# A change to a kernel

A Trainium2 kernel in Tile. Each change is traced through the code before it is run; then its result is given, and at the end why.

## The reference

~~~python
import math
import jax, jax.numpy as jnp
from jax import lax
import numpy as np
D_MODEL = 1024
BATCH = 1
SEQ = 512
DEPTH = 2
DEC_BATCH = 8
DEC_SEQ = 4
PAST_LEN = 4096
PAGE_SIZE = 128
N_RET_HEADS = 4
HD_QK = 128
HD_V = 256
D_RET_QK = N_RET_HEADS * HD_QK
D_RET_V = N_RET_HEADS * HD_V
D_CONV = 1024
CONV_W = 3
D_FF = 2816
CHUNK = 128
ROPE_BASE = 10000.0
NORM_EPS = 1e-6
N_NORMS = 6
IN_SIZES = (D_RET_QK, D_RET_QK, D_RET_V, D_RET_V, D_CONV, D_CONV, D_CONV, 2 * D_MODEL)
N_IN = sum(IN_SIZES)
kernel_name = "retention_shortconv_gated_hybrid_step"
def rmsnorm(x, g):
    xf = x.astype(jnp.float32)
    y = xf * lax.rsqrt(jnp.mean(xf * xf, axis=-1, keepdims=True) + NORM_EPS)
    return (y * g.astype(jnp.float32)).astype(x.dtype)
def head_rmsnorm(x):
    xf = x.astype(jnp.float32)
    return (xf * lax.rsqrt(jnp.mean(xf * xf, axis=-1, keepdims=True) + NORM_EPS)).astype(x.dtype)
def swiglu(x, w_up, w_down):
    gate, up = jnp.split(x @ w_up, 2, axis=-1)
    return (jax.nn.silu(gate) * up) @ w_down
def rotary(x, pos):
    d = x.shape[-1]
    half = d // 2
    inv_freq = ROPE_BASE ** (-(jnp.arange(half, dtype=jnp.float32) * 2.0 / d))
    ang = pos.astype(jnp.float32)[:, None] * inv_freq[None, :]
    cos = jnp.cos(ang)[None, :, None, :]
    sin = jnp.sin(ang)[None, :, None, :]
    xf = x.astype(jnp.float32)
    x1, x2 = xf[..., :half], xf[..., half:]
    return jnp.concatenate([x1 * cos - x2 * sin, x2 * cos + x1 * sin], axis=-1).astype(x.dtype)
def log_gammas():
    gam = 1.0 - jnp.exp(jnp.linspace(math.log(1.0 / 32), math.log(1.0 / 512), N_RET_HEADS, dtype=jnp.float32))
    return jnp.log(gam)
def retention(q, k, v, s0):
    B, T, H, _ = q.shape
    C = math.gcd(T, CHUNK)
    n = T // C
    lg = log_gammas()
    idx = jnp.arange(C, dtype=jnp.float32)
    diff = idx[:, None] - idx[None, :]
    dmat = jnp.where(diff[None] >= 0, jnp.exp(jnp.maximum(diff, 0.0)[None] * lg[:, None, None]), 0.0)
    xi = jnp.exp((idx[:, None] + 1.0) * lg[None, :])[None, :, :, None]
    zeta = jnp.exp((C - 1.0 - idx)[:, None] * lg[None, :])[None, :, :, None]
    g_chunk = jnp.exp(C * lg)[None, :, None, None]
    def to_chunks(t):
        return t.astype(jnp.float32).reshape(B, n, C, H, t.shape[-1]).transpose(1, 0, 2, 3, 4)
    def step(s, blk):
        qc, kc, vc = blk
        scores = jnp.einsum('bihd,bjhd->bhij', qc, kc) * dmat[None]
        inner = jnp.einsum('bhij,bjhe->bihe', scores, vc)
        cross = jnp.einsum('bihd,bhde->bihe', qc, s) * xi
        s_new = g_chunk * s + jnp.einsum('bjhd,bjhe->bhde', kc * zeta, vc)
        return s_new, inner + cross
    s_fin, o = lax.scan(step, s0.astype(jnp.float32), (to_chunks(q), to_chunks(k), to_chunks(v)))
    o = o.transpose(1, 0, 2, 3, 4).reshape(B, T, H, HD_V)
    return o.astype(v.dtype), s_fin.astype(s0.dtype)
def short_conv(a, buf, w):
    T = a.shape[1]
    full = jnp.concatenate([buf.astype(a.dtype), a], axis=1)
    z = sum(w[i] * full[:, i:i + T] for i in range(CONV_W))
    return z, full[:, -(CONV_W - 1):]
def mixer(u, pos, s0, buf0, w_in, conv_w, w_ret_out, w_conv_out, w_o):
    B, T, _ = u.shape
    proj = u @ w_in
    cuts = [int(c) for c in np.cumsum(IN_SIZES)[:-1]]
    q, k, v, g, bg, cg, xc, gates = jnp.split(proj, cuts, axis=-1)
    q = rotary(q.reshape(B, T, N_RET_HEADS, HD_QK), pos)
    k = rotary(k.reshape(B, T, N_RET_HEADS, HD_QK), pos) * (HD_QK ** -0.5)
    v = v.reshape(B, T, N_RET_HEADS, HD_V)
    o, s_new = retention(q, k, v, s0)
    o = head_rmsnorm(o).reshape(B, T, D_RET_V)
    o_ret = (jax.nn.silu(g) * o) @ w_ret_out
    z, buf_new = short_conv(cg * xc, buf0, conv_w)
    o_conv = (bg * z) @ w_conv_out
    gate_r, gate_c = jnp.split(jax.nn.sigmoid(gates), 2, axis=-1)
    merged = gate_r * o_ret + gate_c * o_conv
    return merged @ w_o, s_new, buf_new
def layer(x, pos, s0, buf0, norms, w_ffn1_up, w_ffn1_down, w_in, conv_w, w_ret_out, w_conv_out, w_o,
          w_ffn2_up, w_ffn2_down):
    h = x + 0.5 * rmsnorm(swiglu(rmsnorm(x, norms[0]), w_ffn1_up, w_ffn1_down), norms[1])
    m, s_new, buf_new = mixer(rmsnorm(h, norms[2]), pos, s0, buf0, w_in, conv_w, w_ret_out, w_conv_out, w_o)
    h = h + rmsnorm(m, norms[3])
    h = h + 0.5 * rmsnorm(swiglu(rmsnorm(h, norms[4]), w_ffn2_up, w_ffn2_down), norms[5])
    return h, s_new, buf_new
def setup_inputs(seed: int = 0) -> dict:
    key = jax.random.key(seed)
    ks = jax.random.split(key, 16)
    f32 = jnp.float32
    def nrm(k, shape, scale):
        return jax.random.normal(k, shape, f32) * scale
    return {
        "x_prompt": nrm(ks[0], (BATCH, SEQ, D_MODEL), 1.0),
        "x_sample": nrm(ks[1], (DEC_BATCH, DEC_SEQ, D_MODEL), 1.0),
        "state_ret": nrm(ks[2], (DEPTH, DEC_BATCH, N_RET_HEADS, HD_QK, HD_V), 1.0),
        "state_conv": nrm(ks[3], (DEPTH, DEC_BATCH, CONV_W - 1, D_CONV), 0.5),
        "norms": 1.0 + nrm(ks[4], (DEPTH, N_NORMS, D_MODEL), 0.05),
        "w_ffn1_up": nrm(ks[5], (DEPTH, D_MODEL, 2 * D_FF), D_MODEL ** -0.5),
        "w_ffn1_down": nrm(ks[6], (DEPTH, D_FF, D_MODEL), D_FF ** -0.5),
        "w_in": nrm(ks[7], (DEPTH, D_MODEL, N_IN), D_MODEL ** -0.5),
        "conv_w": nrm(ks[8], (DEPTH, CONV_W, D_CONV), CONV_W ** -0.5),
        "w_ret_out": nrm(ks[9], (DEPTH, D_RET_V, D_MODEL), D_RET_V ** -0.5),
        "w_conv_out": nrm(ks[10], (DEPTH, D_CONV, D_MODEL), D_CONV ** -0.5),
        "w_o": nrm(ks[11], (DEPTH, D_MODEL, D_MODEL), D_MODEL ** -0.5),
        "w_ffn2_up": nrm(ks[12], (DEPTH, D_MODEL, 2 * D_FF), D_MODEL ** -0.5),
        "w_ffn2_down": nrm(ks[13], (DEPTH, D_FF, D_MODEL), D_FF ** -0.5),
    }
def reference(x_prompt, x_sample, state_ret, state_conv, norms, w_ffn1_up, w_ffn1_down, w_in, conv_w,
              w_ret_out, w_conv_out, w_o, w_ffn2_up, w_ffn2_down):
    pos_p = jnp.arange(SEQ, dtype=jnp.int32)
    pos_s = PAST_LEN + jnp.arange(DEC_SEQ, dtype=jnp.int32)
    yp, ys = x_prompt, x_sample
    sp_list, bp_list, ss_list, bs_list = [], [], [], []
    for l in range(DEPTH):
        params = (norms[l], w_ffn1_up[l], w_ffn1_down[l], w_in[l], conv_w[l], w_ret_out[l], w_conv_out[l],
                  w_o[l], w_ffn2_up[l], w_ffn2_down[l])
        s0_p = jnp.zeros((BATCH, N_RET_HEADS, HD_QK, HD_V), x_prompt.dtype)
        b0_p = jnp.zeros((BATCH, CONV_W - 1, D_CONV), x_prompt.dtype)
        yp, sp, bp = layer(yp, pos_p, s0_p, b0_p, *params)
        ys, ss, bs = layer(ys, pos_s, state_ret[l], state_conv[l], *params)
        sp_list.append(sp); bp_list.append(bp); ss_list.append(ss); bs_list.append(bs)
    ret_state_prompt = jnp.stack(sp_list)
    conv_state_prompt = jnp.stack(bp_list)
    ret_state_sample = jnp.stack(ss_list)
    conv_state_sample = jnp.stack(bs_list)
    return (yp, ys, ret_state_prompt, conv_state_prompt, ret_state_sample, conv_state_sample)
_drawn_inputs = setup_inputs
def setup_inputs(seed=0):
    import zlib
    import numpy as np
    out = dict(_drawn_inputs(seed))
    spreads = {}
    factors = {}
    for name, (base, spread) in spreads.items():
        noise = np.random.default_rng([zlib.crc32(name.encode()), seed]).standard_normal(out[name].shape)
        drawn = base * np.exp(spread * noise) if base else spread * noise
        out[name] = __import__('jax').numpy.asarray(drawn.astype(out[name].dtype))
    for name, factor in factors.items():
        out[name] = (out[name] * factor).astype(out[name].dtype)
    return out
~~~

## The kernel

This version passes the check below. Parts that the changes do not touch are left out, as marked.

~~~python
import math
from contextlib import ExitStack
import numpy as np
import concourse.bass as bass
import concourse.tile as tile
from concourse import mybir
F32 = mybir.dt.float32
F32R = mybir.dt.float32r
AF = mybir.ActivationFunctionType
ALU = mybir.AluOpType
DM = 1024
SEQ = 512
DEPTH = 2
NB = 8
TS = 4
NS = NB * TS
NT = SEQ + NS
HALF = NT // 2
# ... lines 19 to 21 left out
DV = 256
DFF = 2816
P = 128
KT = DM // P
FT = DFF // P
PARTS = [(0, 8), (8, 15), (15, 22)]
# ... lines 28 to 42 stand in the diff
    return np.log(gam.astype(np.float64)).astype(np.float32)
def f32exp(x):
    return np.exp(x.astype(np.float32).astype(np.float64)).astype(np.float32)
def constant_table():
    c = np.zeros((P, C_END), np.float32)
    half = DQK // 2
# ... lines 49 to 52 left out
    c[:half, C_COS:C_COS + NT] = cos
    c[half:, C_COS:C_COS + NT] = cos
    c[:half, C_SIN:C_SIN + NT] = sin
    c[half:, C_SIN:C_SIN + NT] = -sin
    lg = log_gammas()
    idx = np.arange(P, dtype=np.float32)
    for h in range(NH):
        c[:, C_XI + h * P:C_XI + (h + 1) * P] = f32exp((idx + 1) * lg[h])[None, :]
        diff = idx[None, :] - idx[:, None]
        c[:, C_DM + h * P:C_DM + (h + 1) * P] = np.where(diff >= 0, f32exp(np.maximum(diff, 0) * lg[h]), 0)
        c[:, C_ZETA + h] = f32exp((P - 1 - idx) * lg[h])
        c[:, C_ZS + h * TS:C_ZS + (h + 1) * TS] = f32exp((TS - 1 - idx[:TS]) * lg[h])[None, :]
        row, col = np.arange(P) % NS, np.arange(NS)
        d = (col[None, :] % TS - row[:, None] % TS).astype(np.float32)
# ... lines 67 to 73 stand in the diff
    for b in range(NB):
        c[:, C_MB + b] = (np.arange(P) % NS) // TS == b
    c[:, C_NEG] = -((np.arange(P) // NS) % 2)
    return c
class Job:
    def __init__(self, w, mv, evac, before=None, after=None):
        self.w, self.mv, self.evac, self.before, self.after = w, mv, evac, before, after
class Trunk:
    def __init__(self, ctx, tc, a):
        self.tc, self.nc, self.a = tc, tc.nc, a
        self.cp = ctx.enter_context(tc.tile_pool(name="const", bufs=1))
        self.up = ctx.enter_context(tc.tile_pool(name="act", bufs=U_BUFS))
        self.tp = ctx.enter_context(tc.tile_pool(name="tmp", bufs=T_BUFS))
        self.wp = ctx.enter_context(tc.tile_pool(name="wts", bufs=1))
        self.pp = ctx.enter_context(tc.tile_pool(name="psum", bufs=1, space=bass.MemoryType.PSUM))
        self.uid = 0
        self.jobs = []
        self.n_loaded = self.n_prepped = 0
        self.raw, self.hl = {}, {}
        self.side = []
        self.clock = self.side_at = 0.0
    def name(self, s):
        self.uid += 1
        return f"{s}_{self.uid}"
    def u(self, s, dt=F32, shape=None):
        return self.up.tile(shape or [P, NT], dt, tag="u", name=self.name(s))
# ... lines 100 to 108 stand in the diff
        return slice(half * HALF, (half + 1) * HALF)
    def load(self, upto):
        while self.n_loaded < min(upto, len(self.jobs)):
            w = self.jobs[self.n_loaded].w
            n = w.shape[1]
            r = self.wp.tile([P, 1024], F32, tag="raw", bufs=RAW_BUFS, name=self.name("raw"))
# ... lines 115 to 121 stand in the diff
            r, n = self.raw.pop(i)
# ... lines 123 to 129 stand in the diff
    def mm(self, ps, w, x, start, stop):
        self.nc.tensor.matmul(out=ps[:, :HALF], lhsT=w, rhs=x, start=start, stop=stop)
    def step(self, i, k, nk, mv, banks):
        hi, lo = self.hl[i]
        ks = slice(k * P, (k + 1) * P)
        xh, xl = mv
        for half, ps in banks:
            self.mm(ps, hi[:, ks], xh[:, self.hs(half)], k == 0, False)
            self.mm(ps, hi[:, ks], xl[:, self.hs(half)], False, False)
        for half, ps in banks:
            self.mm(ps, lo[:, ks], xh[:, self.hs(half)], False, k == nk - 1)
        self.clock += 3 * len(banks) * 0.1157
    def run(self, i):
        j = self.jobs[i]
        self.prep(i + 1 + LOOK)
        if j.before:
            j.before()
        mv = j.mv()
        banks = [(0, self.ps()), (1, self.ps())]
        for k, m in enumerate(mv):
# ... lines 150 to 163 stand in the diff
            return
# ... lines 165 to 180 stand in the diff
        nc.scalar.activation(out=q, in_=y, func=AF.Square)
        nc.vector.scalar_tensor_tensor(out=q, in0=ps[:, :HALF], scalar=-0.5 / d, in1=q, op0=ALU.mult, op1=ALU.mult)
        nc.vector.scalar_tensor_tensor(out=out[:, self.hs(half)], in0=q, scalar=1.5, in1=y, op0=ALU.add, op1=ALU.mult)
    def split(self, hi, lo, x, sl):
        self.nc.scalar.activation(out=hi[:, sl], in_=x[:, sl], func=AF.Copy)
# ... lines 186 to 196 stand in the diff
        up, down = a["w_up"], a["w_down"]
        jobs = []
        ph["y"] = {}
        for pi, (p0, p1) in enumerate(PARTS):
            hh = {}
            def pair(i, hh=hh):
                st = {}
                def mv():
                    return list(zip(ph["xh"], ph["xl"]))
# ... lines 206 to 222 stand in the diff
            def dn(m, pi=pi, p0=p0, p1=p1, hh=hh):
                last = pi == len(PARTS) - 1
                def mv():
                    return [hh[i] for i in range(p0, p1)]
                def ev(half, ps):
                    s = self.hs(half)
                    if pi == 0:
                        if half == 0:
                            ph["y"][m] = self.u("y")
                        nc.scalar.activation(out=ph["y"][m][:, s], in_=ps[:, :HALF], func=AF.Copy)
                    else:
                        y = ph["y"][m][:, s]
                        nc.vector.tensor_tensor(out=y, in0=ps[:, :HALF], in1=y, op=ALU.add)
                        if last:
                            self.y_stats(ph, m, half)
                return Job(down[l, n, m, :, p0 * P:p1 * P], mv, ev)
            jobs += [dn(m) for m in range(KT)]
        return jobs
# ... lines 241 to 247 stand in the diff
        w = a["w_in"]
        jobs = []
        ret, rhl, bz, bzhl, rm, mhl = {}, {}, {}, {}, {}, {}
        ph["y"] = {}
        ph["ret"] = ret
        def mv():
            return list(zip(ph["xh"], ph["xl"]))
        def rot(half, ps, dst, s):
            sl = self.hs(half)
            t = self.t("rot")
            d = dst[:, sl]
            cr, sr = ph["cosr"], ph["sinr"]
            nc.vector.scalar_tensor_tensor(out=d, in0=ps[:, :HALF], scalar=s, in1=cr[:, sl], op0=ALU.mult, op1=ALU.mult)
            for o, i in ((slice(64, 128), slice(0, 64)), (slice(0, 64), slice(64, 128))):
                nc.vector.scalar_tensor_tensor(out=t[o, :], in0=ps[i, :HALF], scalar=s, in1=sr[i, sl],
                                               op0=ALU.mult, op1=ALU.mult)
            nc.vector.tensor_tensor(out=d, in0=d, in1=t, op=ALU.add)
        def head(h):
            st = {"h": h, "v": {}, "sg": {}}
            def ev_q(half, ps):
                if half == 0:
                    st["q"] = self.u("q")
                rot(half, ps, st["q"], 1.0)
            def ev_k(half, ps):
                if half == 0:
                    st["k"] = self.u("k")
                rot(half, ps, st["k"], QK_SCALE)
            def ev_v(e):
                def ev(half, ps):
                    if half == 0:
                        st["v"][e] = self.u("v")
# ... lines 279 to 296 left out
        def conv(f):
            st = {}
            def ev_cg(half, ps):
                t = st[half] = self.t("cg")
                nc.vector.tensor_tensor(out=t, in0=ps[:, :HALF], in1=ph["r2"][:, self.hs(half)], op=ALU.mult)
            def ev_xc(half, ps):
                if half == 0:
                    A = st["A"] = self.u("A")
                    S = st["S"] = self.tp.tile([P, NB, 6], F32, tag="as", bufs=2, name=self.name("as"))
                    nc.gpsimd.memset(A[:, 0:2], 0.0)
                    nc.gpsimd.tensor_copy(S[:, :, 0:2], ph["sc"][:, f])
                A, S = st["A"], st["S"]
# ... lines 309 to 312 left out
                if half == 1:
# ... lines 314 to 317 left out
                    cw = [self.cw[:, (l * 3 + i) * KT + f:(l * 3 + i) * KT + f + 1] for i in range(3)]
# ... lines 319 to 327 left out
            def ev_bg(half, ps):
                s = self.hs(half)
                t = self.t("bg")
                nc.vector.tensor_tensor(out=t, in0=ps[:, :HALF], in1=ph["r"][:, s], op=ALU.mult)
                nc.vector.tensor_tensor(out=st["z"][:, s], in0=st["z"][:, s], in1=t, op=ALU.mult)
                if half == 1:
                    bz[f] = st["z"]
                    if f >= 3:
                        split_bz(f)
            return [Job(w[l, I_CG + f], mv, ev_cg), Job(w[l, I_XC + f], mv, ev_xc), Job(w[l, I_BG + f], mv, ev_bg)]
        def split_bz(f):
            bzhl[f] = (self.u("bh", F32R), self.u("bl", F32R))
            self.split(*bzhl[f], bz.pop(f), slice(0, NT))
        def split_ret(f):
            rhl[f] = (self.u("rh", F32R), self.u("rl", F32R))
            self.split(*rhl[f], ret.pop(f), slice(0, NT))
        def out_pair(m, wi, wo, hl, last):
            st = {}
            def ev_gate(half, ps):
                if half == 0:
                    st["g"] = self.u("gate")
                s = self.hs(half)
                g = st["g"][:, s]
                nc.vector.tensor_tensor(out=g, in0=ps[:, :HALF], in1=ph["r"][:, s], op=ALU.mult)
                nc.scalar.activation(out=g, in_=g, func=AF.Sigmoid)
            def ev_out(half, ps):
                s = self.hs(half)
                g = st["g"][:, s]
                nc.vector.tensor_tensor(out=g, in0=ps[:, :HALF], in1=g, op=ALU.mult)
# ... lines 357 to 367 stand in the diff
                split_ret(f)
# ... lines 369 to 374 stand in the diff
                    ph["y"][m] = self.u("y")
                nc.scalar.activation(out=ph["y"][m][:, self.hs(half)], in_=ps[:, :HALF], func=AF.Copy)
                self.y_stats(ph, m, half)
            return Job(a["w_o"][l, m], lambda: [mhl[f] for f in range(KT)], ev)
        def out_states():
# ... lines 380 to 387 stand in the diff
        jobs[first].before = ready_ret
        first = len(jobs)
        for f in range(3, KT):
            jobs += conv(f)
        jobs[first].before = ready_conv
# ... lines 393 to 403 stand in the diff
    def mix_tables(self, ph, half):
        nc, s = self.nc, self.hs(half)
# ... lines 406 to 412 stand in the diff
        q, k, v, sg = st["q"], st["k"], st["v"], st["sg"]
        ident = self.c(C_ID, P)
        gam4 = float(self.g_sample[h])
        gamc = float(self.g_chunk[h])
        S = slice(SEQ, NT)
# ... lines 418 to 420 left out
        def every_b(at):
            return self.c(at, TS).unsqueeze(1).to_broadcast([P, NB, TS])
        kz, qx = self.tp.tile([P, NS], F32, tag="s", bufs=4, name=self.name("kz")), None
        nc.vector.tensor_tensor(out=bj(kz), in0=bj(k[:, S]), in1=every_b(C_ZS + h * TS), op=ALU.mult)
# ... lines 425 to 428 left out
        nc.vector.tensor_tensor(out=k4[:, :, 1], in0=kb, in1=k4[:, :, 0].bitcast(F32), op=ALU.subtract)
        for e in range(2):
# ... lines 431 to 433 left out
            nc.vector.tensor_tensor(out=v4[:, 1], in0=vb, in1=v4[:, 0].bitcast(F32), op=ALU.subtract)
        kr = self.u("kr")
        nc.vector.tensor_copy(kr[:, 0:128].rearrange("p (i t) -> p i t", i=4), k[:, S].unsqueeze(1).to_broadcast([P, 4, NS]))
        qx = self.tp.tile([P, NS], F32, tag="s", bufs=4, name=self.name("qx"))
        nc.vector.tensor_tensor(out=bj(qx), in0=bj(q[:, S]), in1=every_b(C_XI + h * P), op=ALU.mult)
        qm = self.qm.rearrange("p (b c) -> p b c", c=P + TS)
        nc.vector.tensor_copy(qm[:, :, 0:TS], bj(qx))
        nc.vector.tensor_tensor(out=qm[:, :, NS:NS + TS], in0=bj(qx), in1=qm[:, :, 0:TS].bitcast(F32), op=ALU.subtract)
# ... lines 442 to 444 left out
        def split_state(g):
            hi, lo = d["hl", g] = self.u("s0h", F32R, [P, 2, DV]), self.u("s0l", F32R, [P, 2, DV])
# ... lines 447 to 450 left out
        def s_transposes():
# ... lines 452 to 464 left out
        def s_scores():
# ... lines 466 to 476 left out
        def s_group(g):
            px, py = self.misc(), self.misc()
            hi, lo = d.pop(("hl", g))
            n = 0
            for b in range(2):
                lhsT = self.qm[:, (2 * g + b) * P:(2 * g + b + 1) * P]
                for x in (hi, lo):
                    nc.tensor.matmul(out=px[:, :DV], lhsT=lhsT, rhs=x[:, b], start=n == 0, stop=n == 3 and g != 0)
                    n += 1
            if g == 0:
                nc.tensor.matmul(out=px[:, :DV], lhsT=self.l1, rhs=d["v4"][:, :DV], start=False, stop=True)
            for b in range(2):
                nc.tensor.matmul(out=py[:, b * DV:(b + 1) * DV], lhsT=d["kb", g // 2][:, (2 * g + b) % 4],
                                 rhs=d["v4"][:, :DV], start=True, stop=True)
            self.clock += 0.7
            oc = d["oc"][:64, :DV]
            if g == 0:
                nc.scalar.activation(out=oc, in_=px[:64, :DV], func=AF.Copy)
            else:
                nc.vector.tensor_tensor(out=oc, in0=px[:64, :DV], in1=oc, op=ALU.add)
            s0 = d.pop(("s0", g))
            flat = s0.rearrange("p b e -> p (b e)")
            nc.vector.scalar_tensor_tensor(out=flat, in0=flat, scalar=gam4, in1=py, op0=ALU.mult, op1=ALU.add)
            nc.gpsimd.dma_start(out=a["ret_s"][l, 2 * g:2 * g + 2, h].rearrange("b d e -> d b e"), in_=s0)
            if g + 2 < 4:
                load_state(g + 2)
            if g + 1 < 4:
                split_state(g + 1)
            if g == 1:
                k_masks(1)
        def p_tk():
# ... lines 508 to 513 left out
        def p_tv(i):
            ps = self.misc()
            for c in range(2):
                for e in range(2):
                    at = (2 * i + c) * P
                    nc.tensor.transpose(ps[:, (2 * c + e) * P:(2 * c + e + 1) * P], v[e][:, at:at + P], ident)
            self.clock += 0.44
            d["vn", i] = self.u("vn")
            nc.scalar.activation(out=d["vn", i][:, :SEQ], in_=ps, func=AF.Copy)
        def p_scores():
# ... lines 524 to 536 left out
        def vn(c, e0, e1):
            at = (c % 2) * DV
# ... lines 539 to 541 left out
        def p_states(i):
            ps = self.misc()
            for c in (2 * i, 2 * i + 1):
                nc.tensor.matmul(out=ps[:, (c % 2) * DV:(c % 2 + 1) * DV], lhsT=d["kn"][:, c * P:(c + 1) * P],
                                 rhs=vn(c, 0, DV), start=True, stop=True)
            self.clock += 0.87
            d["S", i] = self.u("S")
            for c in (2 * i, 2 * i + 1):
                u = ps[:, (c % 2) * DV:(c % 2 + 1) * DV]
                if c == 0:
                    nc.vector.tensor_copy(state(1), u)
                else:
                    nc.vector.scalar_tensor_tensor(out=state(c + 1), in0=state(c), scalar=gamc, in1=u,
                                                   op0=ALU.mult, op1=ALU.add)
            if i == 1:
                nc.gpsimd.dma_start(out=a["ret_p"][l, h], in_=state(4))
        def p_out(e):
            ps = self.misc()
            for c in range(4):
                cs = slice(c * P, (c + 1) * P)
                nc.tensor.matmul(out=ps[:, cs], lhsT=vn(c, e * P, (e + 1) * P), rhs=d["sc"][:, cs],
                                 start=True, stop=c == 0)
                if c:
                    nc.tensor.matmul(out=ps[:, cs], lhsT=state(c)[:, e * P:(e + 1) * P], rhs=d["qx"][:, cs],
                                     start=False, stop=True)
            self.clock += 1.52
            d["o", e] = self.u("o")
            nc.scalar.activation(out=d["o", e][:, :SEQ], in_=ps, func=AF.Copy)
        def s_out():
            ps = self.misc()
            for e in range(2):
                nc.tensor.matmul(out=ps[:, e * P:(e + 1) * P], lhsT=d["oc"][:64, e * P:(e + 1) * P],
                                 rhs=self.c(C_SEL, P, 64), start=True, stop=True)
            self.clock += 0.44
            d["acc"] = self.u("hacc")
            q1 = self.u("hsq")
            for e in range(2):
                nc.scalar.activation(out=d["o", e][:, S], in_=ps[:, e * P:e * P + NS], func=AF.Copy)
            nc.scalar.activation(out=d["acc"], in_=d["o", 0], func=AF.Square)
            nc.scalar.activation(out=q1, in_=d["o", 1], func=AF.Square)
            nc.vector.scalar_tensor_tensor(out=d["acc"], in0=q1, scalar=EPS * DV / P, in1=d["acc"],
                                           op0=ALU.add, op1=ALU.add)
            for e in range(2):
                nc.gpsimd.tensor_tensor(out=sg[e], in0=d["o", e], in1=sg[e], op=ALU.mult)
        def h_norm():
            rh = self.u("rh")
            for half in range(2):
                self.rstd(d["acc"], half, rh, DV)
            for e in range(2):
                nc.vector.tensor_tensor(out=sg[e], in0=sg[e], in1=rh, op=ALU.mult)
# ... lines 592 to 681 stand in the diff
        self.g_chunk = f32exp(np.float32(P) * lg)
        self.g_sample = f32exp(np.float32(TS) * lg)
        self.const = self.cp.tile([P, C_END], F32, tag="ct", name="ct")
        self.par = self.cp.tile([P, DEPTH * 6 * KT], F32, tag="par", name="par")
        self.cw = self.cp.tile([P, DEPTH * 3 * KT], F32, tag="cw", name="cw")
# ... lines 687 to 707 stand in the diff
        for ph in phases:
# ... lines 709 to 731 stand in the diff
    w = w.reshape(*b, k // P, P, m // P, P)
    n = len(b)
    return np.ascontiguousarray(w.transpose(*range(n), n + 2, n + 1, n, n + 3)).reshape(*b, m // P, P, k)
def kernel(**inputs):
    import concourse.bacc as bacc
    from concourse.bass_utils import run_bass_kernel_spmd
    i = {n: np.asarray(v) for n, v in inputs.items()}
    x = np.concatenate([i["x_prompt"].reshape(SEQ, DM), i["x_sample"].reshape(NS, DM)], 0)
    arrays = {
        "x": np.ascontiguousarray(x.T).reshape(KT, P, NT),
        "state_ret": np.ascontiguousarray(i["state_ret"]),
        "state_conv": np.ascontiguousarray(
            i["state_conv"].reshape(DEPTH, NB, 2, KT, P).transpose(0, 4, 3, 1, 2)),
        "norms": np.ascontiguousarray(i["norms"].reshape(DEPTH * 6 * KT, P).T),
        "conv_w": np.ascontiguousarray(i["conv_w"].reshape(DEPTH * 3 * KT, P).T),
        "consts": constant_table(),
# ... lines 748 to 754 left out
    outs = {
        "y": (KT, P, NT),
        "ret_p": (DEPTH, NH, DQK, DV),
        "ret_s": (DEPTH, NB, NH, DQK, DV),
        "conv_out": (DEPTH, P, KT, 18),
# ... lines 760 to 777 left out
~~~

## The check

Each version is built for the chip and then run in the instruction-level simulator with its race detector on. The run must end, and the outputs must be finite and agree with the reference within bounds. A version can fail by a data race, a semaphore race, a deadlock, NaN or inf, wrong values, a read of memory that it has not written, or a refusal by the build. The simulator fills memory that was never written with NaN and refuses most reads of bytes that still belong to an earlier tile. Tile gives a tile its slot at its first write; tiles of one tag take their slots in the order in which the code first writes them, while other ready work may be reordered; a deadlock over slots is found when the kernel is built.

## Change 1, to the kernel above

~~~diff
--- before.py
+++ after.py
@@ -28,15 +28,16 @@
 EPS = 1e-6
 QK_SCALE = DQK ** -0.5
 C_COS, C_SIN, C_XI, C_DM = 0, 544, 1088, 1600
-C_ID, C_ONE, C_SEL = 2112, 2240, 2368
-C_ZETA, C_ZS, C_MS, C_MB, C_NEG = 2496, 2500, 2516, 2644, 2652
-C_END = 2656
+C_ID, C_SEL = 2112, 2240
+C_ZETA, C_ZS, C_MS, C_MB, C_NEG = 2368, 2372, 2388, 2516, 2524
+C_END = 2528
 I_Q, I_K, I_V, I_G, I_BG, I_CG, I_XC, I_GR, I_GC = 0, 4, 8, 16, 24, 32, 40, 48, 56
 RAW_BUFS = 3
 HL_BUFS = 6
 LOOK = 4
-U_BUFS = 57
-T_BUFS = 8
+U_BUFS = 47
+T_BUFS = 12
+TAIL = 5
 def log_gammas():
     lin = np.linspace(math.log(1.0 / 32), math.log(1.0 / 512), NH, dtype=np.float32)
     gam = np.float32(1.0) - np.exp(lin.astype(np.float64)).astype(np.float32)
@@ -67,7 +68,6 @@
         same = (col[None, :] // TS == row[:, None] // TS) & (d >= 0)
         c[:, C_MS + h * NS:C_MS + (h + 1) * NS] = np.where(same, f32exp(np.maximum(d, 0) * lg[h]), 0)
     c[:, C_ID:C_ID + P] = np.eye(P)
-    c[:, C_ONE:C_ONE + P] = 1
     for i in range(NS):
         c[i, C_SEL + i] = 1
         c[NS + i, C_SEL + i] = 1
@@ -100,9 +100,9 @@
     def t(self, s, dt=F32):
         return self.tp.tile([P, HALF], dt, tag="t", name=self.name(s))
     def ps(self):
-        return self.pp.tile([P, 512], F32, tag="mm", bufs=6, name=self.name("mm"))
+        return self.pp.tile([P, 512], F32, tag="mm", bufs=4, name=self.name("mm"))
     def misc(self):
-        return self.pp.tile([P, 512], F32, tag="misc", bufs=2, name=self.name("misc"))
+        return self.pp.tile([P, 512], F32, tag="misc", bufs=4, name=self.name("misc"))
     def c(self, at, n, rows=P):
         return self.const[:rows, at:at + n]
     def hs(self, half):
@@ -115,7 +115,7 @@
             self.nc.sync.dma_start(out=r[:, :n], in_=w)
             self.raw[self.n_loaded] = (r, n)
             self.n_loaded += 1
-    def prep(self, upto):
+    def prep(self, upto, eng=None):
         while self.n_prepped < min(upto, len(self.jobs)):
             i = self.n_prepped
             self.load(i + 1)
@@ -123,7 +123,7 @@
             hi = self.wp.tile([P, 1024], F32R, tag="whi", bufs=HL_BUFS, name=self.name("whi"))
             lo = self.wp.tile([P, 1024], F32R, tag="wlo", bufs=HL_BUFS, name=self.name("wlo"))
             self.nc.scalar.activation(out=hi[:, :n], in_=r[:, :n], func=AF.Copy)
-            self.nc.vector.tensor_tensor(out=lo[:, :n], in0=r[:, :n], in1=hi[:, :n].bitcast(F32), op=ALU.subtract)
+            (eng or self.nc.vector).tensor_tensor(out=lo[:, :n], in0=r[:, :n], in1=hi[:, :n].bitcast(F32), op=ALU.subtract)
             self.hl[i] = (hi, lo)
             self.n_prepped += 1
             self.load(i + 1 + RAW_BUFS)
@@ -150,14 +150,17 @@
             self.step(i, k, len(mv), m, banks)
             self.tick()
         for half, ps in banks:
-            j.evac(half, ps)
+            self.evac(j, half, ps)
         if j.after:
             j.after()
+    def evac(self, j, half, ps):
+        rest = j.evac(half, ps)
+        if rest:
+            rest()
     def tick(self, drain=False):
         while self.side and (drain or self.clock - self.side_at >= self.side[0][0]):
             self.side.pop(0)[1]()
-            self.side_at = self.clock
-    def square_sum(self, acc, half, src, f, pool=True):
+    def square_sum(self, acc, half, src, f, later=None):
         nc = self.nc
         if f == 0:
             nc.scalar.activation(out=acc[:, self.hs(half)], in_=src, func=AF.Square)
@@ -165,16 +168,19 @@
         q = self.t("sq")
         nc.scalar.activation(out=q, in_=src, func=AF.Square)
         a = acc[:, self.hs(half)]
-        if f == KT - 1:
+        if f < KT - 1:
+            nc.gpsimd.tensor_tensor(out=a, in0=a, in1=q, op=ALU.add)
+            return
+        def last():
             nc.vector.scalar_tensor_tensor(out=a, in0=q, scalar=EPS * DM / P, in1=a, op0=ALU.add, op1=ALU.add)
-        elif pool:
-            nc.gpsimd.tensor_tensor(out=a, in0=a, in1=q, op=ALU.add)
+        if later is None:
+            last()
         else:
-            nc.vector.tensor_tensor(out=a, in0=a, in1=q, op=ALU.add)
+            later.append(last)
     def rstd(self, acc, half, out, d):
         nc = self.nc
         ps = self.misc()
-        nc.tensor.matmul(out=ps[:, :HALF], lhsT=self.c(C_ONE, P), rhs=acc[:, self.hs(half)], start=True, stop=True)
+        nc.tensor.matmul(out=ps[:, :HALF], lhsT=self.ones, rhs=acc[:, self.hs(half)], start=True, stop=True)
         self.clock += 0.457
         y, q = self.t("y0"), self.t("yq")
         nc.scalar.activation(out=y, in_=ps[:, :HALF], func=AF.Abs_reciprocal_sqrt, scale=1.0 / d)
@@ -186,11 +192,6 @@
         self.nc.vector.tensor_tensor(out=lo[:, sl], in0=x[:, sl], in1=hi[:, sl].bitcast(F32), op=ALU.subtract)
     def gain(self, l, n, f):
         return self.par[:, (l * 6 + n) * KT + f:(l * 6 + n) * KT + f + 1]
-    def scaled_split(self, hi, lo, f, half, g):
-        nc, s = self.nc, self.hs(half)
-        nc.scalar.activation(out=hi[:, s], in_=self.x[f][:, s], func=AF.Copy, scale=g)
-        nc.vector.scalar_tensor_tensor(out=lo[:, s], in0=self.x[f][:, s], scalar=g, in1=hi[:, s].bitcast(F32),
-                                       op0=ALU.mult, op1=ALU.subtract)
     def ffn_jobs(self, ph):
         nc, a = self.nc, self.a
         l, n = ph["l"], ph["n"]
@@ -206,17 +207,19 @@
                 def ev_gate(half, ps):
                     g = st[half] = self.t("sg")
                     nc.vector.tensor_tensor(out=g, in0=ps[:, :HALF], in1=ph["r"][:, self.hs(half)], op=ALU.mult)
-                    nc.scalar.activation(out=g, in_=g, func=AF.Silu)
+                    return lambda: nc.scalar.activation(out=g, in_=g, func=AF.Silu)
                 def ev_up(half, ps):
                     if half == 0:
                         hh[i] = (self.u("hh", F32R), self.u("hl", F32R))
                     s = self.hs(half)
                     t = self.t("tu")
                     nc.vector.tensor_tensor(out=t, in0=ps[:, :HALF], in1=ph["r"][:, s], op=ALU.mult)
-                    nc.vector.tensor_tensor(out=t, in0=t, in1=st[half], op=ALU.mult)
                     hi, lo = hh[i]
-                    nc.scalar.activation(out=hi[:, s], in_=t, func=AF.Copy)
-                    nc.vector.tensor_tensor(out=lo[:, s], in0=t, in1=hi[:, s].bitcast(F32), op=ALU.subtract)
+                    def rest():
+                        nc.vector.tensor_tensor(out=t, in0=t, in1=st[half], op=ALU.mult)
+                        nc.scalar.activation(out=hi[:, s], in_=t, func=AF.Copy)
+                        nc.vector.tensor_tensor(out=lo[:, s], in0=t, in1=hi[:, s].bitcast(F32), op=ALU.subtract)
+                    return rest
                 return [Job(up[l, n, i], mv, ev_gate), Job(up[l, n, FT + i], mv, ev_up)]
             for i in range(p0, p1):
                 jobs += pair(i)
@@ -241,7 +244,8 @@
     def y_stats(self, ph, m, half):
         if m == 0 and half == 0:
             ph["yacc"] = self.u("yacc")
-        self.square_sum(ph["yacc"], half, ph["y"][m][:, self.hs(half)], m)
+        later = ph.setdefault("last", []) if half else None
+        self.square_sum(ph["yacc"], half, ph["y"][m][:, self.hs(half)], m, later)
     def mix_jobs(self, ph):
         nc, a = self.nc, self.a
         l = ph["l"]
@@ -357,11 +361,17 @@
                 if not last:
                     rm[m] = st["g"]
                     return
-                if half == 0:
+                if half == 0 and (m < 3 or m == KT - 1):
                     mhl[m] = (self.u("mh", F32R), self.u("ml", F32R))
                 nc.vector.tensor_tensor(out=g, in0=rm[m][:, s], in1=g, op=ALU.add)
-                self.split(*mhl[m], st["g"], s)
+                if m in mhl:
+                    self.split(*mhl[m], st["g"], s)
+                elif half == 1:
+                    rm[m] = st["g"]
             return [Job(w[l, wi + m], mv, ev_gate), Job(wo[l, m], lambda: [hl[f] for f in range(KT)], ev_out)]
+        def square_r():
+            ph["r2"] = self.u("r2")
+            nc.gpsimd.tensor_tensor(out=ph["r2"], in0=ph["r"], in1=ph["r"], op=ALU.mult)
         def ready_ret():
             self.tick(drain=True)
             for f in range(KT):
@@ -369,6 +379,10 @@
         def ready_conv():
             for f in range(3):
                 split_bz(f)
+        def ready_merged():
+            for m in range(3, KT - 1):
+                mhl[m] = (self.u("mh", F32R), self.u("ml", F32R))
+                self.split(*mhl[m], rm.pop(m), slice(0, NT))
         def wo(m):
             def ev(half, ps):
                 if half == 0:
@@ -380,8 +394,10 @@
             nc.gpsimd.dma_start(out=a["conv_out"][l], in_=ph["cs"])
         for h in range(NH):
             jobs += head(h)
+        first = len(jobs)
         for f in range(3):
             jobs += conv(f)
+        jobs[first].before = square_r
         first = len(jobs)
         for m in range(KT):
             jobs += out_pair(m, I_GR, a["w_ret_out"], rhl, False)
@@ -393,11 +409,12 @@
         jobs[-1].after = out_states
         for m in range(KT):
             jobs += out_pair(m, I_GC, a["w_conv_out"], bzhl, True)
+        jobs[-1].before = ready_merged
         jobs += [wo(m) for m in range(KT)]
         return jobs
     def mix_start(self, ph):
         nc, l = self.nc, ph["l"]
-        ph["cosr"], ph["sinr"], ph["r2"] = self.u("cosr"), self.u("sinr"), self.u("r2")
+        ph["cosr"], ph["sinr"] = self.u("cosr"), self.u("sinr")
         ph["sc"] = self.tp.tile([P, KT, NB, 2], F32, tag="sc", bufs=1, name=self.name("sc"))
         ph["cs"] = self.tp.tile([P, KT, 18], F32, tag="cs", bufs=1, name=self.name("cs"))
         nc.gpsimd.dma_start(out=ph["sc"], in_=self.a["state_conv"][l])
@@ -406,7 +423,6 @@
         r = ph["r"][:, s]
         nc.vector.tensor_tensor(out=ph["cosr"][:, s], in0=r, in1=self.c(C_COS, NT)[:, s], op=ALU.mult)
         nc.vector.tensor_tensor(out=ph["sinr"][:, s], in0=r, in1=self.c(C_SIN, NT)[:, s], op=ALU.mult)
-        nc.gpsimd.tensor_tensor(out=ph["r2"][:, s], in0=r, in1=r, op=ALU.mult)
     def retention(self, ph, st):
         nc, a = self.nc, self.a
         h, l = st["h"], ph["l"]
@@ -592,90 +608,167 @@
                 ph["ret"][2 * h + e] = sg[e]
             d.clear()
         self.side_at = self.clock
-        self.side += [(1.5, s_transposes), (1.0, s_scores)]
-        self.side += [(2.0, lambda g=g: s_group(g)) for g in range(4)]
-        self.side += [(1.5, p_tk), (1.0, lambda: p_tv(0)), (1.0, lambda: p_tv(1)), (1.0, p_scores),
-                      (1.0, lambda: p_states(0)), (1.0, lambda: p_states(1)),
-                      (2.0, lambda: p_out(0)), (1.5, lambda: p_out(1)), (1.5, s_out), (4.0, h_norm)]
-    def run_part(self, i, half):
-        j = self.jobs[i]
-        mv = j.mv()
+        self.side += [(1.5, s_transposes), (3.0, p_tk), (4.5, s_scores), (6.0, lambda: p_tv(0)), (7.5, lambda: s_group(0)),
+                      (9.0, lambda: p_tv(1)), (11.5, lambda: s_group(1)), (13.0, p_scores), (15.5, lambda: s_group(2)),
+                      (17.0, lambda: p_states(0)), (19.5, lambda: s_group(3)), (21.0, lambda: p_states(1)),
+                      (24.0, lambda: p_out(0)), (26.5, lambda: p_out(1)), (29.0, s_out), (34.0, h_norm)]
+    def run_part(self, i, half, mid=None, at=0):
+        mv = self.jobs[i].mv()
         ps = self.ps()
         for k, m in enumerate(mv):
             self.step(i, k, len(mv), m, [(half, ps)])
+            if mid and k == at:
+                mid()
         return ps
-    def post_chain(self, ph, nxt, f, half):
-        nc, s = self.nc, self.hs(half)
-        t = self.t("yg")
-        nc.vector.scalar_tensor_tensor(out=t, in0=ph["y"][f][:, s], scalar=self.gpost(ph, f), in1=ph["ry"][:, s],
-                                       op0=ALU.mult, op1=ALU.mult)
-        nc.vector.tensor_tensor(out=self.x[f][:, s], in0=self.x[f][:, s], in1=t, op=ALU.add)
-        if nxt is None:
-            nc.sync.dma_start(out=self.a["y"][f, :, s], in_=self.x[f][:, s])
-        else:
-            self.pre_chain(nxt, f, half)
-    def pre_chain(self, nxt, f, half):
-        if half == 0:
-            if f == 0:
-                nxt["xh"], nxt["xl"] = [], []
-                nxt["acc"], nxt["r"] = self.u("acc"), self.u("r")
-            nxt["xh"].append(self.u("xh", F32R))
-            nxt["xl"].append(self.u("xl", F32R))
-        self.scaled_split(nxt["xh"][f], nxt["xl"][f], f, half, self.gain(nxt["l"], nxt["pre"], f))
-        self.square_sum(nxt["acc"], half, self.x[f][:, self.hs(half)], f)
     def gpost(self, ph, f):
         at = (ph["l"] * 3 + ph["pre"] // 2) * KT + f
         return self.gp[:, at:at + 1]
-    def head_jobs(self, nxt, i0, half, mid=None):
-        banks = [self.ps() for _ in range(3)]
+    def pre_tiles(self, nxt):
+        nxt["acc"], nxt["r"] = self.u("acc"), self.u("r")
+        nxt["xh"] = [self.u("xh", F32R) for _ in range(KT)]
+        nxt["xl"] = [self.u("xl", F32R) for _ in range(KT)]
+    def pre_hi(self, nxt, f, half):
+        s = self.hs(half)
+        self.nc.scalar.activation(out=nxt["xh"][f][:, s], in_=self.x[:, f, s], func=AF.Copy,
+                                  scale=self.gain(nxt["l"], nxt["pre"], f))
+    def pre_lo(self, nxt, f, half):
+        s = self.hs(half)
+        self.nc.vector.scalar_tensor_tensor(
+            out=nxt["xl"][f][:, s], in0=self.x[:, f, s], scalar=self.gain(nxt["l"], nxt["pre"], f),
+            in1=nxt["xh"][f][:, s].bitcast(F32), op0=ALU.mult, op1=ALU.subtract)
+    def pre_sum(self, nxt, f, half):
+        self.square_sum(nxt["acc"], half, self.x[:, f, self.hs(half)], f)
+    def chain(self, ph, nxt, half):
+        nc, s = self.nc, self.hs(half)
+        ts = {}
+        def scale(f):
+            t = ts[f] = self.t("yg")
+            nc.vector.scalar_tensor_tensor(out=t, in0=ph["y"][f][:, s], scalar=self.gpost(ph, f), in1=ph["ry"][:, s],
+                                           op0=ALU.mult, op1=ALU.mult)
+        def add(f):
+            x = self.x[:, f, s]
+            nc.vector.tensor_tensor(out=x, in0=x, in1=ts.pop(f), op=ALU.add)
+            if nxt is None:
+                nc.sync.dma_start(out=self.a["y"][f, :, s], in_=x)
+            else:
+                self.pre_hi(nxt, f, half)
+        def finish(f):
+            self.pre_lo(nxt, f, half)
+            self.pre_sum(nxt, f, half)
+        plan = [(f, 0, scale, f) for f in range(KT)]
+        plan += [(f + 1, 1, add, f) for f in range(KT)]
+        if nxt is not None:
+            plan += [(f + 2, 2, finish, f) for f in range(KT)]
+        at = 0
+        for t, _, fn, f in sorted(plan, key=lambda p: p[:2]):
+            if int(t) > at:
+                yield int(t)
+                at = int(t)
+            fn(f)
+        yield at + 1
+    def head_jobs(self, nxt, i0, half, hooks):
+        banks = [self.ps() if 3 * half + n < 4 else self.misc() for n in range(3)]
         for k in range(KT):
             for n in range(3):
                 self.step(i0 + n, k, KT, (nxt["xh"][k], nxt["xl"][k]), [(half, banks[n])])
-            if mid and k == 1:
-                mid()
+            if k in hooks:
+                hooks[k]()
         return banks
     def boundary(self, ph, nxt, i):
-        tail = [i, i + 1, i + 2]
-        self.prep(i + 3)
+        pool = self.nc.gpsimd
+        tail = [i + n for n in range(TAIL)]
+        self.prep(i + HL_BUFS)
+        self.nc.scalar.preload_act_table(AF.Abs_reciprocal_sqrt)
+        ph["ry"] = self.u("ry")
         for n in tail:
-            self.jobs[n].evac(0, self.run_part(n, 0))
-        self.prep(i + 5)
-        self.jobs[tail[0]].evac(1, self.run_part(tail[0], 1))
-        ph["ry"] = self.u("ry")
-        self.rstd(ph["yacc"], 0, ph["ry"], DM)
-        ps1 = self.run_part(tail[1], 1)
-        ps2 = self.run_part(tail[2], 1)
-        for f in range(KT):
-            self.post_chain(ph, nxt, f, 0)
-            if f == 2:
-                self.jobs[tail[1]].evac(1, ps1)
-            if f == 4:
-                self.jobs[tail[2]].evac(1, ps2)
+            self.evac(self.jobs[n], 0, self.run_part(n, 0))
+        parts = [self.run_part(tail[0], 1, lambda: self.rstd(ph["yacc"], 0, ph["ry"], DM), 5)]
+        parts += [self.run_part(n, 1) for n in tail[1:]]
+        self.evac(self.jobs[tail[0]], 1, parts[0])
+        if nxt is not None:
+            self.pre_tiles(nxt)
+        for step in self.chain(ph, nxt, 0):
+            if step % 2 == 0 and 0 < step // 2 < TAIL:
+                self.evac(self.jobs[tail[step // 2]], 1, parts[step // 2])
+                self.prep(min(i + HL_BUFS + step // 2, i + TAIL + 3))
+        def mid():
+            ph["last"].pop()()
+            self.rstd(ph["yacc"], 1, ph["ry"], DM)
+            for step in self.chain(ph, nxt, 1):
+                if step == 3 and nxt is not None:
+                    self.prep(i + TAIL + 4, pool)
         if nxt is None:
-            self.rstd(ph["yacc"], 1, ph["ry"], DM)
-            for f in range(KT):
-                self.post_chain(ph, nxt, f, 1)
-            return
-        self.prep(i + 6)
-        def mid():
-            self.rstd(ph["yacc"], 1, ph["ry"], DM)
-            for f in range(KT):
-                self.post_chain(ph, nxt, f, 1)
-        self.enter(nxt, i + 3, mid)
-    def enter(self, nxt, i0, mid):
+            mid()
+        else:
+            self.enter(nxt, i + TAIL, {3: mid})
+    def enter(self, nxt, i0, hooks):
+        nc = self.nc
         if nxt["kind"] == "mix":
             self.mix_start(nxt)
-        banks = [self.head_jobs(nxt, i0, 0, mid)]
-        self.rstd(nxt["acc"], 0, nxt["r"], DM)
-        def tables():
-            self.rstd(nxt["acc"], 1, nxt["r"], DM)
-        banks.append(self.head_jobs(nxt, i0, 1))
-        tables()
+        def free(banks):
+            ts = []
+            for ps in banks:
+                t = self.t("out")
+                nc.scalar.activation(out=t, in_=ps[:, :HALF], func=AF.Copy)
+                ts.append(t)
+            return ts
+        outs = [free(self.head_jobs(nxt, i0, 0, hooks))]
+        self.prep(i0 + 5, nc.gpsimd)
+        outs.append(free(self.head_jobs(nxt, i0, 1, {1: lambda: self.rstd(nxt["acc"], 0, nxt["r"], DM)})))
+        self.prep(i0 + 6)
+        self.rstd(nxt["acc"], 1, nxt["r"], DM)
+        self.prep(i0 + 7)
         for half in range(2):
             if nxt["kind"] == "mix":
                 self.mix_tables(nxt, half)
             for n in range(3):
-                self.jobs[i0 + n].evac(half, banks[half][n])
+                self.evac(self.jobs[i0 + n], half, outs[half][n])
+    def begin(self, ph):
+        nc, a = self.nc, self.a
+        nc.sync.dma_start(out=self.par, in_=a["norms"])
+        xin = a["x"].rearrange("f p t -> p f t")
+        raw = [self.wp.tile([P, 1024], F32, tag="raw", bufs=RAW_BUFS, name=self.name("raw")) for _ in range(3)]
+        hl = self.hl
+        for n in range(3):
+            hl[n] = (self.wp.tile([P, 1024], F32R, tag="whi", bufs=HL_BUFS, name=self.name("whi")),
+                     self.wp.tile([P, 1024], F32R, tag="wlo", bufs=HL_BUFS, name=self.name("wlo")))
+        self.pre_tiles(ph)
+        A, B = self.hs(0), self.hs(1)
+        for g in range(2):
+            fs, ks = slice(4 * g, 4 * g + 4), slice(512 * g, 512 * g + 512)
+            nc.sync.dma_start(out=self.x[:, fs, A], in_=xin[:, fs, A])
+            for n in range(3):
+                nc.sync.dma_start(out=raw[n][:, ks], in_=self.jobs[n].w[:, ks])
+        for g in range(2):
+            fs = slice(4 * g, 4 * g + 4)
+            nc.sync.dma_start(out=self.x[:, fs, B], in_=xin[:, fs, B])
+        self.n_loaded = self.n_prepped = 3
+        for g in range(2):
+            ks = slice(512 * g, 512 * g + 512)
+            for n in range(4):
+                self.pre_hi(ph, 4 * g + n, 0)
+                self.pre_lo(ph, 4 * g + n, 0)
+                if n < 3:
+                    hi, lo = hl[n]
+                    nc.scalar.activation(out=hi[:, ks], in_=raw[n][:, ks], func=AF.Copy)
+                    nc.vector.tensor_tensor(out=lo[:, ks], in0=raw[n][:, ks], in1=hi[:, ks].bitcast(F32), op=ALU.subtract)
+        self.load(6)
+        for f in range(KT):
+            self.pre_sum(ph, f, 0)
+        for f in range(KT):
+            self.pre_hi(ph, f, 1)
+            self.pre_lo(ph, f, 1)
+        self.prep(4)
+        for f in range(KT):
+            self.pre_sum(ph, f, 1)
+        self.enter(ph, 0, {})
+        nc.sync.dma_start(out=self.const, in_=a["consts"])
+        nc.sync.dma_start(out=self.cw, in_=a["conv_w"])
+        for l in range(DEPTH):
+            for n, s in ((0, 0.5), (1, 1.0), (2, 0.5)):
+                src = self.par[:, (l * 6 + 2 * n + 1) * KT:(l * 6 + 2 * n + 2) * KT]
+                nc.vector.tensor_scalar(out=self.gp[:, (l * 3 + n) * KT:(l * 3 + n + 1) * KT], in0=src, scalar1=s,
+                                        scalar2=None, op0=ALU.mult)
     def trunk(self):
         nc, a = self.nc, self.a
         lg = log_gammas()
@@ -687,21 +780,11 @@
         self.gp = self.cp.tile([P, DEPTH * 3 * KT], F32, tag="gp", name="gp")
         self.qm = self.cp.tile([P, NB * (P + TS)], F32R, tag="qm", name="qm")
         self.l1 = self.cp.tile([P, P], F32R, tag="l1", name="l1")
-        nc.scalar.dma_start(out=self.par, in_=a["norms"])
-        self.x = []
-        for f in range(KT):
-            x = self.u("x")
-            nc.scalar.dma_start(out=x, in_=a["x"][f])
-            self.x.append(x)
-        nc.scalar.dma_start(out=self.const, in_=a["consts"])
-        nc.scalar.dma_start(out=self.cw, in_=a["conv_w"])
+        self.x = self.cp.tile([P, KT, NT], F32, tag="x", name="x")
+        self.ones = self.cp.tile([P, P], F32, tag="ones", name="ones")
+        nc.gpsimd.memset(self.ones, 1.0)
         nc.gpsimd.memset(self.qm.bitcast(F32), 0.0)
         nc.gpsimd.memset(self.l1.bitcast(F32), 0.0)
-        for l in range(DEPTH):
-            for n, s in ((0, 0.5), (1, 1.0), (2, 0.5)):
-                src = self.par[:, (l * 6 + 2 * n + 1) * KT:(l * 6 + 2 * n + 2) * KT]
-                nc.vector.tensor_scalar(out=self.gp[:, (l * 3 + n) * KT:(l * 3 + n + 1) * KT], in0=src, scalar1=s,
-                                        scalar2=None, op0=ALU.mult)
         phases, starts = [], []
         for l in range(DEPTH):
             phases += [dict(kind="ffn", l=l, n=0, pre=0), dict(kind="mix", l=l, pre=2), dict(kind="ffn", l=l, n=1, pre=4)]
@@ -709,23 +792,16 @@
             starts.append(len(self.jobs))
             self.jobs += self.mix_jobs(ph) if ph["kind"] == "mix" else self.ffn_jobs(ph)
         starts.append(len(self.jobs))
-        self.load(RAW_BUFS)
-        first = phases[0]
-        for half in range(2):
-            for f in range(KT):
-                self.pre_chain(first, f, half)
-            if half == 0:
-                self.prep(3)
-        self.enter(first, 0, None)
+        self.begin(phases[0])
         for n, ph in enumerate(phases):
             i1 = starts[n + 1]
-            for i in range(starts[n] + 3, i1 - 3):
+            for i in range(starts[n] + 3, i1 - TAIL):
                 self.run(i)
-            self.boundary(ph, phases[n + 1] if n + 1 < len(phases) else None, i1 - 3)
+            self.boundary(ph, phases[n + 1] if n + 1 < len(phases) else None, i1 - TAIL)
 def build(nc, dram):
     with tile.TileContext(nc) as tc, ExitStack() as ctx:
         t = Trunk(ctx, tc, dram)
-        with tc.manual_schedule():
+        with tc.manual_schedule(engines={mybir.EngineType.PE, mybir.EngineType.SP}):
             t.trunk()
 def tiles_of(w):
     *b, k, m = w.shape
~~~

### Trace

1. Hunks in order.
 - Constants: `C_ONE` is dropped, `U_BUFS` 57 to 47, `T_BUFS` 8 to 12, `TAIL = 5`.
 - PSUM: `mm` 6 to 4, `misc` 2 to 4.
 - `prep` takes an engine; `evac` calls a returned closure; `tick` no longer moves `side_at`.
 - `square_sum` can defer its last add; `rstd` reads `self.ones`.
 - FFN evacuations split in two.
 - `mhl[3..6]` is made in `ready_merged`; `r2` in `square_r`.
 - The retention side list is interleaved.
 - `boundary`, `enter` and `chain` are rewritten; `begin` is new.
 - `x` becomes one const tile [P, 8, 544].
 - Manual order is kept for PE and SP only.

2. Constant columns. ID 2112–2240, SEL 2240–2368, ZETA 4, ZS 16 to 2388, MS 128 to 2516, MB 8 to 2524, NEG 2524, end 2528. No overlap. `rstd`, the only printed user of ones, reads `self.ones`, set by `nc.gpsimd.memset(self.ones, 1.0)` before `begin`.

3. SBUF bytes per partition, from printed tags.
 - const: 10112+384+192+192+4224+512+17408+512 = 33536.
 - u: 47×2176 = 102272.
 - t: 12×1088 = 13056.
 - Small tags (as, sc, cs, s): 1984.
 - Weights: 15×4096 = 61440.
 - Total 212288, under the about 208 KiB that the Trainium skill's SBUF page gives as usable.
 - The old sum is 16128+124032+8704+1984+61440 = 212288 too, so the trade is byte-neutral and any hidden tag counts equally in both.
 - PSUM: 4+4 = 8 banks.

4. Does the tail overrun `mm`? `parts` runs five half-1 jobs, each with a `ps()`, and the first evacuation is written after all five. The fifth tile needs the slot of `parts[0]`. Its reader, `self.evac(self.jobs[tail[0]], 1, parts[0])`, uses ACT, DVE and Pool, which are outside the manual engine set. It needs `y` (made at half 0) and one `t` tile, ordered after `rstd`'s two. That `rstd` matmul sits inside `parts[0]`, at k = 5, ahead of part 4 on PE; the down jobs have 7 k steps (15..21), so k = 5 exists. Nothing it needs depends on the fifth tile, so PE merely stalls. No cycle.

5. Are all tails evacuated? With a next phase the plan's times run 0..9, so `chain` yields 1..10; without one, 1..9. Steps 2, 4, 6, 8 occur in both, evacuating tails 1..4. The deferred add is appended at m = 7, half 1, and `mid` pops it before `rstd(ph["yacc"], 1, ...)`. Half 0 passes `None` and adds at once, before the first `rstd`.

6. Weight slots, six deep. `prep(i+6)` fills up to i+5, reusing job i-1, already run. During the chain, i+6 and i+7 reuse jobs i and i+1, whose matmuls are issued. `mid` fills i+8 (job i+2), then `enter` fills i+9, i+10, and i+11, the last reusing i0, after both `head_jobs`. Raw loads always follow the prep of the index three below. The order holds on SP.

7. `head_jobs` banks. Half 0 takes three `mm`; half 1 takes `ps()` once (3 < 4) and `misc` twice, with `rstd` a third `misc` tile. Within four each. `free` copies to `t`: six outs plus two `rstd` tiles make 8; a rot or sg/tu set stays under 12.

8. Operands of the copied outs. `rot` now reads `ps[i, :HALF]` and `sr[i, sl]` both from SBUF, both starting at partition 0 or both at 64, so no two-quadrant input pair arises. The evacuations slice `:HALF` of a [P, HALF] tile, in bounds.

9. Count of u tiles. FFN boundary: y 8, hh 14, yacc, ry, next xh/xl/acc/r 18 = 42. Ret out-pairs: xh/xl 16, rhl 16, r, r2, bz 3, rm 8 = 45. Conv out-pairs: base 33 (xh/xl 16, bzhl 16, r), plus eight rm. At m = 2 the peak is 43 live + gate + two mhl = 46. For m = 3..6 it is 45, because the sum stays in one tile until `ready_merged`. That runs as `before` of the m = 7 output job, after the last gate freed xh/xl. All are within 47.

10. Does interleaving retention exceed 47? Head 2's side work beside head 3: 29 held (xh/xl 16, r, cosr, sinr, four ret, six head tiles), about 8 setup tiles, then tiles freed as k, v and the states finish; the estimate stays near 43. With head 3 and conv it is near 44. Some tiles are in lines left out, so this is an estimate, not a proof. The absolute times end at 34; a head's six jobs alone advance the clock 33.3, plus side work of several units, so one list empties before the next begins. Relative order within s and within p is unchanged.

11. `ready_merged` values: `rm[m]` is read for both halves before half 1 replaces it with the sum. `mhl[7]` is made at half 0 of its own evacuation. `wo` reads all eight later. `square_r` runs before the first conv job and both halves of `r` exist by then.

12. `begin`. `par` is loaded before `pre_hi`; each x and raw range is loaded before its split. `enter` with the first FFN phase uses neither `const` nor `gp`, both written afterwards and first used in later code. `load(6)` takes indices 3..5; `prep(4)` pops 3. All consistent.

13. New builder calls: `preload_act_table`, `manual_schedule(engines=...)`, and a Pool subtract writing float32r. The Trainium skill does not say anything on `preload_act_table`. Pool operands are SBUF only, so the PSUM ban is not touched.

14. Weighing. No certain fault is found. The riskiest access is the fifth half-1 PSUM tile in `boundary`, closed by `self.evac(self.jobs[tail[0]], 1, parts[0])` running on engines that do not wait for PE's later matmuls. Next is slot pressure on `u`, at 46 of 47 in the printed count, with hidden retention tiles leaving some chance of a build deadlock. The forecast is a pass.

Verdict before the run: it passes the check (chance of passing: 80 in 100).

### Result

The version passed the check.

## Why change 1 passed

A near version gave wrong values:

~~~text
output 0 (1, 512, 1024): relative error 3.522e-01 (under 2e-2 is asked for); farthest at (0, 287, 179): 1.521876573562622 for -3.5527095794677734
output 1 (8, 4, 1024): relative error 5.281e-01 (under 2e-2 is asked for); farthest at (1, 1, 831): 4.822164535522461 for 0.38336676359176636
output 2 (2, 1, 4, 128, 256): relative error 2.946e-01 (under 2e-2 is asked for); farthest at (1, 0, 3, 60, 94): -0.051943838596343994 for 2.555995464324951
output 3 (2, 1, 2, 1024): relative error 3.025e-01 (under 2e-2 is asked for); farthest at (1, 0, 0, 755): 2.102476119995117 for -0.3926388621330261
[cut]
~~~

From that version to this one:

~~~diff
--- before.py
+++ after.py
@@ -367,5 +367,5 @@
                 if m in mhl:
                     self.split(*mhl[m], st["g"], s)
-                else:
+                elif half == 1:
                     rm[m] = st["g"]
             return [Job(w[l, wi + m], mv, ev_gate), Job(wo[l, m], lambda: [hl[f] for f in range(KT)], ev_out)]
~~~

The change keeps the merged sum for `m` 3 to 6 as one plain tile until `ready_merged` splits it, and it stores that tile under `rm[m]`, the name that still holds the retention term. `ev_out` runs twice per job, half 0 then half 1, and each run reads `in0=rm[m][:, s]`. The old tile must therefore stay under that name until the half-1 read is written. `elif half == 1:` ensures this, since the rebinding follows the add of the second half.

The near version has `else:`, so `rm[m]` becomes `st["g"]` at half 0. At half 1 both inputs of the add are then the same slice: twice the gated convolution term, with the retention term of columns 272 to 543 lost. `ready_merged` splits that finite result.

The message fits. The farthest prompt token is 287, inside the second half. All 32 sample columns lie in that half, and output 1 has the larger error (5.281e-01 against 3.522e-01). Both printed state outputs are farthest at layer index 1; layer 0's states are formed before its merge. The deciding rule is in the code: a Python name selects the tile when an instruction is traced, and Tile orders whichever tile was named.

The trace in hindsight. The forecast was right. Step 11 decided it: `rm[m]` is read for both halves before it is replaced, which is exactly what the near version breaks. The recounts hold: 212288 bytes before and after, eight banks, 42, 45 and 46 of 47 `u` tiles, and 33.3 for six jobs. Step 10 rested on left-out lines and an estimate of 43 to 44 tiles; step 13 rested on new builder calls. The pass settles both for the build: no slot deadlock was found, and `preload_act_table` and `manual_schedule(engines=...)` were accepted. Step 14 ranked the fifth half-1 PSUM tile as riskiest, yet the near run shows that the `rm[m]` rebinding was at least as delicate. Behaviour on a chip was not run.

To carry over. When a change stores a result under a name that the same callback reads on each half, trace both calls by hand and check that the rebinding comes after the last read of the old tile.
